# Band attention scores on the Vector engine: fused add, scale and row maximum per head row, key rotation moved into the score matmuls, and the Vector loop over bands unrolled

A Trainium2 kernel in raw Bass, reviewed for correctness before it was run.

## The reference

~~~python
import math
import jax, jax.numpy as jnp
from jax import lax
import numpy as np
D_MODEL = 1024
BATCH = 1
SEQ = 512
DEPTH = 1
DEC_BATCH = 1
DEC_SEQ = 64
PAST_LEN = 512
CHUNK = 64
SSM_WIDTH = D_MODEL
SSM_GROUP = 16
SSM_GROUPS = SSM_WIDTH // SSM_GROUP
SSM_STATE = 64
N_HEADS = 16
HEAD_DIM = 64
N_KV_HEADS = 4
Q_PER_KV = N_HEADS // N_KV_HEADS
ATT_WIDTH = N_HEADS * HEAD_DIM
KV_WIDTH = N_KV_HEADS * HEAD_DIM
WINDOW = 128
WIN_CHUNKS = WINDOW // CHUNK
N_MEM = 256
X_HEADS = 4
X_HEAD_DIM = D_MODEL // X_HEADS
X_WIDTH = X_HEADS * X_HEAD_DIM
D_FF = 4 * D_MODEL
EPS = 1e-6
NEG_INF = -1e30
OFF_Q = SSM_WIDTH
OFF_K = OFF_Q + ATT_WIDTH
OFF_V = OFF_K + KV_WIDTH
OFF_GS = OFF_V + KV_WIDTH
OFF_GA = OFF_GS + D_MODEL
IN_WIDTH = OFF_GA + D_MODEL
kernel_name = "hybrid_s5_swa_streaming_step"
def rmsnorm(x, g):
    x32 = x.astype(jnp.float32)
    y = x32 * lax.rsqrt(jnp.mean(x32 * x32, axis=-1, keepdims=True) + EPS) * g.astype(jnp.float32)
    return y.astype(x.dtype)
def cmul(ar, ai, br, bi):
    return ar * br - ai * bi, ar * bi + ai * br
def alibi_slopes():
    h = jnp.arange(1, N_HEADS + 1, dtype=jnp.float32)
    return jnp.exp2(-8.0 * h / N_HEADS)
def ssm_discretize(a_re, a_im, log_dt, b_re, b_im):
    dt = jnp.exp(log_dt.astype(jnp.float32))[:, None]
    ar = a_re.astype(jnp.float32)
    ai = a_im.astype(jnp.float32)
    mag = jnp.exp(dt * ar)
    abar_re = mag * jnp.cos(dt * ai)
    abar_im = mag * jnp.sin(dt * ai)
    den = ar * ar + ai * ai
    nr = abar_re - 1.0
    ni = abar_im
    f_re = (nr * ar + ni * ai) / den
    f_im = (ni * ar - nr * ai) / den
    br = b_re.astype(jnp.float32)
    bi = b_im.astype(jnp.float32)
    bbar_re, bbar_im = cmul(f_re[..., None], f_im[..., None], br, bi)
    return abar_re, abar_im, bbar_re, bbar_im
def scan_combine(e1, e2):
    a1r, a1i, b1r, b1i = e1
    a2r, a2i, b2r, b2i = e2
    ar, ai = cmul(a2r, a2i, a1r, a1i)
    br, bi = cmul(a2r, a2i, b1r, b1i)
    return ar, ai, br + b2r, bi + b2i
def ssm_block(u, h_re, h_im, disc, c_re, c_im):
    abar_re, abar_im, bbar_re, bbar_im = disc
    bsz, length = u.shape[0], u.shape[1]
    ug = u.reshape(bsz, length, SSM_GROUPS, SSM_GROUP)
    bu_re = jnp.einsum('blgk,gpk->blgp', ug, bbar_re)
    bu_im = jnp.einsum('blgk,gpk->blgp', ug, bbar_im)
    ah_re, ah_im = cmul(abar_re, abar_im, h_re, h_im)
    bu_re = bu_re.at[:, 0].add(ah_re)
    bu_im = bu_im.at[:, 0].add(ah_im)
    a_re = jnp.broadcast_to(abar_re, bu_re.shape)
    a_im = jnp.broadcast_to(abar_im, bu_im.shape)
    _, _, s_re, s_im = lax.associative_scan(scan_combine, (a_re, a_im, bu_re, bu_im), axis=1)
    y = (jnp.einsum('blgp,gkp->blgk', s_re, c_re.astype(jnp.float32))
         - jnp.einsum('blgp,gkp->blgk', s_im, c_im.astype(jnp.float32)))
    return y.reshape(bsz, length, SSM_WIDTH), s_re[:, -1], s_im[:, -1]
def ssm_prompt(u, disc, c_re, c_im):
    bsz, length = u.shape[0], u.shape[1]
    n_chunks = length // CHUNK
    ub = u.reshape(bsz, n_chunks, CHUNK, SSM_WIDTH).transpose(1, 0, 2, 3)
    h0 = jnp.zeros((bsz, SSM_GROUPS, SSM_STATE), jnp.float32)
    def step(carry, u_blk):
        y_blk, hr, hi = ssm_block(u_blk, carry[0], carry[1], disc, c_re, c_im)
        return (hr, hi), y_blk
    (h_re, h_im), y = lax.scan(step, (h0, h0), ub)
    return y.transpose(1, 0, 2, 3).reshape(bsz, length, SSM_WIDTH), h_re, h_im
def band_attention(q, k, v, key_valid, sinks):
    nq, ns = q.shape[2], k.shape[2]
    scores = jnp.einsum('bnqkrd,bnskd->bnkrqs', q, k).astype(jnp.float32) * (HEAD_DIM ** -0.5)
    dist = jnp.abs(WINDOW + jnp.arange(nq)[:, None] - jnp.arange(ns)[None, :]).astype(jnp.float32)
    slopes = alibi_slopes().reshape(N_KV_HEADS, Q_PER_KV)[:, :, None, None]
    scores = scores - slopes * dist
    scores = jnp.where(key_valid[None, :, None, None, None, :], scores, NEG_INF)
    sink = sinks.astype(jnp.float32).reshape(N_KV_HEADS, Q_PER_KV)[:, :, None, None]
    m = jnp.maximum(jnp.max(scores, axis=-1, keepdims=True), sink)
    p = jnp.exp(scores - m)
    denom = jnp.sum(p, axis=-1, keepdims=True) + jnp.exp(sink - m)
    probs = (p / denom).astype(v.dtype)
    return jnp.einsum('bnkrqs,bnskd->bnqkrd', probs, v)
def swa_prompt(q, k, v, sinks):
    bsz, length = q.shape[0], q.shape[1]
    n_chunks = length // CHUNK
    qb = q.reshape(bsz, n_chunks, CHUNK, N_KV_HEADS, Q_PER_KV, HEAD_DIM)
    def band(t):
        tp = jnp.pad(t, ((0, 0), (WINDOW, 0), (0, 0), (0, 0)))
        blocks = tp.reshape(bsz, n_chunks + WIN_CHUNKS, CHUNK, N_KV_HEADS, HEAD_DIM)
        return jnp.concatenate([blocks[:, w:w + n_chunks] for w in range(WIN_CHUNKS + 1)], axis=2)
    key_pos = jnp.arange(n_chunks)[:, None] * CHUNK - WINDOW + jnp.arange(WINDOW + CHUNK)[None, :]
    out = band_attention(qb, band(k), band(v), key_pos >= 0, sinks)
    return out.reshape(bsz, length, ATT_WIDTH), k[:, -WINDOW:], v[:, -WINDOW:]
def swa_sample(q, k, v, cache_k, cache_v, sinks):
    bsz, nq = q.shape[0], q.shape[1]
    kk = jnp.concatenate([cache_k, k], axis=1)
    vv = jnp.concatenate([cache_v, v], axis=1)
    qb = q.reshape(bsz, 1, nq, N_KV_HEADS, Q_PER_KV, HEAD_DIM)
    valid = jnp.ones((1, WINDOW + nq), dtype=bool)
    out = band_attention(qb, kk[:, None], vv[:, None], valid, sinks)
    return out.reshape(bsz, nq, ATT_WIDTH), kk[:, -WINDOW:], vv[:, -WINDOW:]
def cross_attention(h, mk, mv, w_xq, w_xo):
    bsz, length = h.shape[0], h.shape[1]
    q = (h @ w_xq).reshape(bsz, length, X_HEADS, X_HEAD_DIM)
    s = jnp.einsum('blhd,bmhd->bhlm', q, mk).astype(jnp.float32) * (X_HEAD_DIM ** -0.5)
    p = jax.nn.softmax(s, axis=-1).astype(mv.dtype)
    o = jnp.einsum('bhlm,bmhd->blhd', p, mv).reshape(bsz, length, X_WIDTH)
    return o @ w_xo
def layer_forward(x, lp, mem_kv, ssm_h, win_kv):
    bsz, length = x.shape[0], x.shape[1]
    h = rmsnorm(x, lp['norm_mix_pre'])
    z = h @ lp['w_in']
    u, q, k, v, g_s, g_a = jnp.split(z, [OFF_Q, OFF_K, OFF_V, OFF_GS, OFF_GA], axis=-1)
    q = q.reshape(bsz, length, N_HEADS, HEAD_DIM)
    k = k.reshape(bsz, length, N_KV_HEADS, HEAD_DIM)
    v = v.reshape(bsz, length, N_KV_HEADS, HEAD_DIM)
    disc = ssm_discretize(lp['ssm_a_re'], lp['ssm_a_im'], lp['ssm_log_dt'], lp['ssm_b_re'], lp['ssm_b_im'])
    u32 = u.astype(jnp.float32)
    if ssm_h is None:
        y_ssm, h_re, h_im = ssm_prompt(u32, disc, lp['ssm_c_re'], lp['ssm_c_im'])
        att, win_k, win_v = swa_prompt(q, k, v, lp['attn_sinks'])
    else:
        y_ssm, h_re, h_im = ssm_block(u32, ssm_h[0], ssm_h[1], disc, lp['ssm_c_re'], lp['ssm_c_im'])
        att, win_k, win_v = swa_sample(q, k, v, win_kv[0], win_kv[1], lp['attn_sinks'])
    y_ssm = jax.nn.gelu(y_ssm + lp['ssm_d'].astype(jnp.float32) * u32)
    y_ssm = (y_ssm * jax.nn.sigmoid(y_ssm @ lp['w_glu'])).astype(x.dtype)
    mixed = jax.nn.sigmoid(g_s) * (y_ssm @ lp['p_ssm']) + jax.nn.sigmoid(g_a) * (att @ lp['p_att'])
    x = x + rmsnorm(mixed @ lp['w_out'], lp['norm_mix_post'])
    h = rmsnorm(x, lp['norm_x_pre'])
    x = x + rmsnorm(cross_attention(h, mem_kv[0], mem_kv[1], lp['w_xq'], lp['w_xo']), lp['norm_x_post'])
    h = rmsnorm(x, lp['norm_ff_pre'])
    x = x + rmsnorm(jnp.square(jax.nn.relu(h @ lp['w_ff1'])) @ lp['w_ff2'], lp['norm_ff_post'])
    return x, (win_k, win_v, h_re, h_im)
def setup_inputs(seed: int = 0) -> dict:
    key = jax.random.key(seed)
    ks = iter(jax.random.split(key, 48))
    f32 = jnp.float32
    def nrm(shape, scale):
        return jax.random.normal(next(ks), shape, f32) * scale
    def gain():
        return 1.0 + nrm((DEPTH, D_MODEL), 0.05)
    a_im = jnp.pi * jnp.arange(SSM_STATE, dtype=f32)
    return {
        'x_prompt': nrm((BATCH, SEQ, D_MODEL), 1.0),
        'x_sample': nrm((DEC_BATCH, DEC_SEQ, D_MODEL), 1.0),
        'mem_prompt': nrm((BATCH, N_MEM, D_MODEL), 1.0),
        'cache_win_k': nrm((DEPTH, DEC_BATCH, WINDOW, N_KV_HEADS, HEAD_DIM), 1.0),
        'cache_win_v': nrm((DEPTH, DEC_BATCH, WINDOW, N_KV_HEADS, HEAD_DIM), 1.0),
        'state_ssm_re': nrm((DEPTH, DEC_BATCH, SSM_GROUPS, SSM_STATE), 0.3),
        'state_ssm_im': nrm((DEPTH, DEC_BATCH, SSM_GROUPS, SSM_STATE), 0.3),
        'cache_mem_k': nrm((DEPTH, DEC_BATCH, N_MEM, X_HEADS, X_HEAD_DIM), 1.0),
        'cache_mem_v': nrm((DEPTH, DEC_BATCH, N_MEM, X_HEADS, X_HEAD_DIM), 1.0),
        'norm_mix_pre': gain(),
        'norm_mix_post': gain(),
        'w_in': nrm((DEPTH, D_MODEL, IN_WIDTH), D_MODEL ** -0.5),
        'ssm_a_re': -0.5 + nrm((DEPTH, SSM_GROUPS, SSM_STATE), 0.01),
        'ssm_a_im': a_im + nrm((DEPTH, SSM_GROUPS, SSM_STATE), 0.01),
        'ssm_log_dt': jax.random.uniform(next(ks), (DEPTH, SSM_GROUPS), f32, math.log(1e-3), math.log(1e-1)),
        'ssm_b_re': nrm((DEPTH, SSM_GROUPS, SSM_STATE, SSM_GROUP), (2 * SSM_GROUP) ** -0.5),
        'ssm_b_im': nrm((DEPTH, SSM_GROUPS, SSM_STATE, SSM_GROUP), (2 * SSM_GROUP) ** -0.5),
        'ssm_c_re': nrm((DEPTH, SSM_GROUPS, SSM_GROUP, SSM_STATE), SSM_STATE ** -0.5),
        'ssm_c_im': nrm((DEPTH, SSM_GROUPS, SSM_GROUP, SSM_STATE), SSM_STATE ** -0.5),
        'ssm_d': nrm((DEPTH, SSM_WIDTH), 1.0),
        'w_glu': nrm((DEPTH, SSM_WIDTH, SSM_WIDTH), SSM_WIDTH ** -0.5),
        'attn_sinks': nrm((DEPTH, N_HEADS), 0.5),
        'p_ssm': nrm((DEPTH, SSM_WIDTH, D_MODEL), SSM_WIDTH ** -0.5),
        'p_att': nrm((DEPTH, ATT_WIDTH, D_MODEL), ATT_WIDTH ** -0.5),
        'w_out': nrm((DEPTH, D_MODEL, D_MODEL), D_MODEL ** -0.5),
        'norm_x_pre': gain(),
        'norm_x_post': gain(),
        'norm_mem': gain(),
        'w_xq': nrm((DEPTH, D_MODEL, X_WIDTH), D_MODEL ** -0.5),
        'w_xk': nrm((DEPTH, D_MODEL, X_WIDTH), D_MODEL ** -0.5),
        'w_xv': nrm((DEPTH, D_MODEL, X_WIDTH), D_MODEL ** -0.5),
        'w_xo': nrm((DEPTH, X_WIDTH, D_MODEL), X_WIDTH ** -0.5),
        'norm_ff_pre': gain(),
        'norm_ff_post': gain(),
        'w_ff1': nrm((DEPTH, D_MODEL, D_FF), D_MODEL ** -0.5),
        'w_ff2': nrm((DEPTH, D_FF, D_MODEL), D_FF ** -0.5),
    }
def reference(x_prompt, x_sample, mem_prompt, cache_win_k, cache_win_v, state_ssm_re, state_ssm_im,
              cache_mem_k, cache_mem_v, norm_mix_pre, norm_mix_post, w_in, ssm_a_re, ssm_a_im, ssm_log_dt,
              ssm_b_re, ssm_b_im, ssm_c_re, ssm_c_im, ssm_d, w_glu, attn_sinks, p_ssm, p_att, w_out,
              norm_x_pre, norm_x_post, norm_mem, w_xq, w_xk, w_xv, w_xo, norm_ff_pre, norm_ff_post,
              w_ff1, w_ff2):
    params = dict(norm_mix_pre=norm_mix_pre, norm_mix_post=norm_mix_post, w_in=w_in,
                  ssm_a_re=ssm_a_re, ssm_a_im=ssm_a_im, ssm_log_dt=ssm_log_dt, ssm_b_re=ssm_b_re,
                  ssm_b_im=ssm_b_im, ssm_c_re=ssm_c_re, ssm_c_im=ssm_c_im, ssm_d=ssm_d, w_glu=w_glu,
                  attn_sinks=attn_sinks, p_ssm=p_ssm, p_att=p_att, w_out=w_out,
                  norm_x_pre=norm_x_pre, norm_x_post=norm_x_post, norm_mem=norm_mem,
                  w_xq=w_xq, w_xk=w_xk, w_xv=w_xv, w_xo=w_xo,
                  norm_ff_pre=norm_ff_pre, norm_ff_post=norm_ff_post, w_ff1=w_ff1, w_ff2=w_ff2)
    bp = mem_prompt.shape[0]
    xp, xs = x_prompt, x_sample
    wkp, wvp, srp, sip, mkp, mvp = [], [], [], [], [], []
    wks, wvs, srs, sis = [], [], [], []
    for l in range(DEPTH):
        lp = {name: arr[l] for name, arr in params.items()}
        mm = rmsnorm(mem_prompt, lp['norm_mem'])
        mk = (mm @ lp['w_xk']).reshape(bp, N_MEM, X_HEADS, X_HEAD_DIM)
        mv = (mm @ lp['w_xv']).reshape(bp, N_MEM, X_HEADS, X_HEAD_DIM)
        xp, (k_p, v_p, hr_p, hi_p) = layer_forward(xp, lp, (mk, mv), None, None)
        ssm_h = (state_ssm_re[l].astype(jnp.float32), state_ssm_im[l].astype(jnp.float32))
        xs, (k_s, v_s, hr_s, hi_s) = layer_forward(xs, lp, (cache_mem_k[l], cache_mem_v[l]), ssm_h,
                                                  (cache_win_k[l], cache_win_v[l]))
        wkp.append(k_p); wvp.append(v_p); srp.append(hr_p); sip.append(hi_p)
        mkp.append(mk); mvp.append(mv)
        wks.append(k_s); wvs.append(v_s); srs.append(hr_s); sis.append(hi_s)
    y_prompt, y_sample = xp, xs
    win_k_prompt = jnp.stack(wkp)
    win_v_prompt = jnp.stack(wvp)
    ssm_re_prompt = jnp.stack(srp)
    ssm_im_prompt = jnp.stack(sip)
    mem_k_prompt = jnp.stack(mkp)
    mem_v_prompt = jnp.stack(mvp)
    win_k_sample = jnp.stack(wks)
    win_v_sample = jnp.stack(wvs)
    ssm_re_sample = jnp.stack(srs)
    ssm_im_sample = jnp.stack(sis)
    return (y_prompt, y_sample, win_k_prompt, win_v_prompt, ssm_re_prompt, ssm_im_prompt,
            mem_k_prompt, mem_v_prompt, win_k_sample, win_v_sample, ssm_re_sample, ssm_im_sample)
_drawn_inputs = setup_inputs
def setup_inputs(seed=0):
    import zlib
    import numpy as np
    out = dict(_drawn_inputs(seed))
    spreads = {}
    factors = {'ssm_a_re': 54.385, 'attn_sinks': 6.217}
    for name, (base, spread) in spreads.items():
        noise = np.random.default_rng([zlib.crc32(name.encode()), seed]).standard_normal(out[name].shape)
        drawn = base * np.exp(spread * noise) if base else spread * noise
        out[name] = __import__('jax').numpy.asarray(drawn.astype(out[name].dtype))
    for name, factor in factors.items():
        out[name] = (out[name] * factor).astype(out[name].dtype)
    return out
~~~

## The kernel before

This version passed the check below.

Parts that the change does not touch are left out, as marked.

~~~python
import math
from contextlib import ExitStack
import concourse.bass as bass
from concourse import mybir
F32 = mybir.dt.float32
F32R = mybir.dt.float32r
I32 = mybir.dt.int32
ACT = mybir.ActivationFunctionType
ALU = mybir.AluOpType
AX = mybir.AxisListType
P = 128
D = 1024
KT = D // P
TP, TS = 512, 64
TT = TP + TS
HT = TT // 2
EPS = 1e-6
NMEM = 256
CH = 64
NKV, HD = 4, 64
KV = NKV * HD
PAIRS = 32
SB = 4
NB = TT // SB
NBP = TP // SB
PB = 4
MAGIC = 1.5 * 2.0 ** 23
TWO_PI = 2 * math.pi
# ... lines 29 to 31 left out
T_Z, T_PATT, T_GLU, T_PSSM, T_WOUT = 0, 36, 44, 52, 60
T_XK, T_XV, T_XQ, T_XO, T_FF = 68, 76, 84, 92, 100
QUARTERS = 4
T_END = T_FF + 16 * QUARTERS
AHEAD = 3
SSM_SLABS = {m: list(range(12 + 3 * m, 15 + 3 * m)) for m in range(8)}
G_MIX_PRE, G_MIX_POST, G_X_PRE, G_X_POST, G_MEM, G_FF_PRE, G_FF_POST, G_D = range(8)
VEC_ROWS = ("norm_mix_pre", "norm_mix_post", "norm_x_pre", "norm_x_post", "norm_mem", "norm_ff_pre", "norm_ff_post",
            "ssm_d")
class Chain:
    def __init__(self, eng, sem):
        self.eng, self.sem, self.base, self.k, self.i, self.per = eng, sem, 0, 0, None, 0
    def __call__(self, ins):
        self.k += 1
        ins.then_inc(self.sem, 1)
        self.eng.wait_ge(self.sem, self.base + self.k + (0 if self.i is None else self.i * self.per))
    def enter(self, i, first, per):
        self.base += self.k - first * per
        self.k, self.i, self.per, self.first = 0, i, per, first
    def leave(self, end):
        assert self.k == self.per, (self.k, self.per)
        self.base += end * self.per
        self.k, self.i = 0, None
def build(nc, a):
    ds = bass.ds
    ctx = ExitStack()
    with ctx:
        def at(off, name, shape, dt=F32):
            with ExitStack() as s:
                if off:
                    s.enter_context(nc.sbuf_tensor(f"below_{name}", [P, off // 4], F32))
                return s.enter_context(nc.sbuf_tensor(name, shape, dt))
        X0 = 5120
        A0 = X0 + KT * TT * 4
        W0 = A0 + 2 * KT * TT * 4
        N0 = W0 + 10 * KT * P * 4
        Z0 = N0 + 5 * TT * 4
        S0 = Z0 + 20 * TT * 4
        ident = at(0, "ident", [P, P])
        ones = at(512, "ones", [P, P])
        gains = at(1024, "gains", [P, 64])
        eps = at(1280, "eps", [P, 1])
        halfpi = at(1312, "halfpi", [P, 1])
        sink = at(1344, "sink", [P, 8])
        cidx = at(1376, "cidx", [P, NB])
        cmask = at(1952, "cmask", [P, NB])
        fin = at(2528, "fin", [P, 2, PAIRS, 2])
        init = at(3040, "init", [P, 2, PAIRS])
        a4init = at(3296, "a4init", [P, 2, PAIRS])
        mstat = at(3552, "mstat", [P, 8])
        negm = at(3584, "negm", [P, 2, 8])
        den = at(3648, "den", [P, 2, 8])
        rden = at(3712, "rden", [P, 2, 8])
        esink = at(3776, "esink", [P, 2, 8])
        memss = at(3840, "memss", [P, 8])
        mxw = at(3872, "mxw", [P, 8])
        xss = at(3904, "xss", [P, 3, 8])
        rms = at(4032, "rms", [P, 2, 8])
        magic = at(4096, "magic", [P, 2])
        tst = at(4128, "tst", [P, 6, 5])
        nst = at(4256, "nst", [P, 8, 5])
        fold = at(4608, "fold", [P, P])
        aH = at(A0, "aH", [P, KT, TT], F32R)
        aL = at(A0 + KT * TT * 4, "aL", [P, KT, TT], F32R)
        wraw = [at(W0 + s * 4096, f"wraw{s}", [P, KT, P]) for s in range(2)] + [at(S0 + 32768, "wraw2", [P, KT, P])] + \
               [at(Z0 + 8 * TT * 4 + s * 4096, f"wraw{3 + s}", [P, KT, P]) for s in range(2)]
        wH = [at(W0 + (2 + s) * 4096, f"wH{s}", [P, KT, P], F32R) for s in range(4)]
        wL = [at(W0 + (6 + s) * 4096, f"wL{s}", [P, KT, P], F32R) for s in range(4)]
        sq = at(N0, "sq", [P, 2, TT])
        raw = at(N0 + 2 * TT * 4, "raw", [P, 2, TT])
        z = at(Z0, "z", [P, 20, TT])
        Q0 = Z0 + 8 * TT * 4
        q4 = at(Q0, "q4", [P, 4, TT // CH, 2 * CH])
        K0 = Z0 + 16 * TT * 4
        xin = at(Q0, "xin", [P, 5, D])
        xn = at(Z0, "xn", [P, 2, D])
        xsq = [at(X0 + i * 4096, f"xsq{i}", [P, D]) for i in range(4)] + [at(N0, "xsq4", [P, D])]
        craw = at(Q0 + 20480, "craw", [P, 2, 8, HD])
        st5 = at(Q0 + 24576, "st5", [PAIRS, 5, P])
        vecs = at(Q0 + 27136, "vecs", [64, P])
        off = [S0]
        def nxt(name, shape, dt=F32):
            n = 4
            for s in shape[1:]:
                n *= s
            r = at(off[0], name, shape, dt)
            off[0] += (n + 31) // 32 * 32
            return r
        btab = nxt("btab", [P, 2, 16, PAIRS])
# ... lines 121 to 124 left out
        gmix = at(S0 + 4096, "gmix", [P, D])
        dz = at(off[0], "dz", [P, 32, PAIRS])
        xt = nxt("xt", [P, 2, SB, P])
        toep = [nxt("toep0", [P, P])]
        rho = [nxt("rho0", [P, PB, NB])]
        prod = nxt("prod", [P, 2, PB, SB + 1, 16])
        braw = at(off[0], "braw", [PAIRS, 2, P, 16])
        rot = nxt("rot", [P, 4, PB, NB])
        hs = nxt("hs", [P, 2, PB, NB + 1])
        er, ei = ([nxt(f"{n}0", [P, PB, NB])] for n in ("er", "ei"))
        turns = nxt("turns", [P, PB, NB])
        assert off[0] <= S0 + 52700, off[0] - S0
        off[0] = X0
        zm.append(nxt("zm1", [P, 2, PB, SB + 1, 32]))
        zm.append(nxt("zm2", [P, 2, PB, SB + 1, 32]))
        toep.append(nxt("toep1", [P, P]))
        for n, l in (("rho", rho), ("er", er), ("ei", ei)):
            l.append(nxt(f"{n}1", [P, PB, NB]))
        assert off[0] <= A0
        fb = at(N0 + 4 * TT * 4, "fb", [P, 2, SB, PAIRS])
        npwi = at(N0 + 4 * TT * 4 + 1024, "npwi", [P, 5, PAIRS])
        thl = at(N0 + 4 * TT * 4 + 1664, "thl", [P, 3, PAIRS])
        earg = raw
        sc = [at(A0 + b * 6144, f"sc{b}", [P, 8, 192]) for b in range(2)]
        kx = at(A0 + 28672, "kx", [P, 2, TT])
        ksx = at(A0 + 28672 + 2 * TT * 4, "ksx", [P, 2, 192])
        off[0] = A0 + 12288
        vp = nxt("vp", [P, 9, KV])
        bias = nxt("bias", [P, 8, 192])
# ... lines 154 to 220 left out
        gp = ctx.enter_context(nc.psum_tensor("gp", [P, 4, 512], F32))
        sp_ = ctx.enter_context(nc.psum_tensor("sp", [P, 4, 512], F32))
        gates = nc.dram_tensor("gates_scratch", (16, P, TT), F32).ap()
        x2_away = nc.dram_tensor("x2_scratch", (P, 4, D), F32).ap()
# ... lines 225 to 231 left out
        def sem(name):
            return ctx.enter_context(nc.semaphore(name))
# ... lines 234 to 380 left out
        UNITS = ("h", 0, 1, 2, 3)
        FF2_BANK = ({"h": gp[:, 0, :], 0: sp_[:, 0, :], 1: sp_[:, 1, :], 2: sp_[:, 2, :], 3: sp_[:, 3, :]},
                    {"h": gp[:, 0, :], 0: gp[:, 1, :], 1: gp[:, 2, :], 2: gp[:, 3, :], 3: sp_[:, 0, :]})
        ROWS = (0, 1, "h", 2, 3)
        FIRST_HALF = {"h": gp[:, 0, :], 0: gp[:, 1, :], 1: gp[:, 2, :], 2: gp[:, 3, :], 3: sp_[:, 0, :]}
        OUT_BANK = ((FIRST_HALF, {0: sp_[:, 1, :], 1: sp_[:, 2, :], "h": sp_[:, 3, :], 2: gp[:, 2, :], 3: gp[:, 3, :]}),
                    (FIRST_HALF, {0: sp_[:, 1, :], 1: sp_[:, 2, :], "h": sp_[:, 3, :], 2: gp[:, 0, :], 3: gp[:, 1, :]}))
        FOLD_BANK = ((gp[0:TS, 1, :], gp[0:TS, 1, :]), (gp[0:TS, 2, :], gp[0:TS, 3, :]))
        T_OUT = (T_WOUT, T_XO)
        TURN_BANK = (sp_[:, 2:4], sp_[:, 2:4], sp_[:, 2:4], gp[:, 0:2])
        MIX_BANK = (gp[:, 0:2], sp_[:, 2:4], sp_[:, 0:2], sp_[:, 2:4])
        KV_BANK = [[gp[:, 2 * (n % 2) + m, :] for m in range(2)] for n in range(4)]
        FIRST = (gp[:, 0], gp[:, 2], gp[:, 3], gp[:, 1])
        SECOND = (sp_[:, 2], sp_[:, 3], sp_[:, 0], sp_[:, 1])
        ROW_BANKS = ({0: sp_[:, 0:2], 1: sp_[:, 0:2], "h": sp_[:, 2:4], 2: sp_[:, 0:2], 3: sp_[:, 2:4]},
                     {0: sp_[:, 0:2], 1: sp_[:, 2:4], "h": sp_[:, 0:2], 2: sp_[:, 2:4], 3: sp_[:, 0:2]})
        FF1_PAIR = [[None, None, None, None, "g1", "g0", "s", "g1"]] + [["s", "g0", "g1", "s", "g0", "g1", "s", "g1"]] * 3
        PAIR = {"g0": gp[:, 0:2], "g1": gp[:, 2:4], "s": sp_[:, 2:4]}
# ... lines 399 to 406 left out
        PRODUCTS = ("RA0", "T2", "T1", "RA1", "T3", "RB1", "T4")
        OPERANDS = ("T2", "T1", "RA", "T3", "RB1", "T4")
# ... lines 409 to 431 left out
        PAIR_BANK = ((sp_[:, 2, 0:HT], sp_[:, 3, 0:HT], sp_[:, 1, 0:HT], gp[:, 0, 0:HT]),
# ... lines 433 to 457 left out
        N_RAW = 16
        ACT_BEFORE = {T_Z: 0, T_PATT: 36, T_GLU: 36, T_PSSM: 44, T_XK: 44, T_XQ: 52}
        DVE_BEFORE = {T_Z: 0, T_PATT: 0, T_GLU: 8, T_PSSM: 8, T_WOUT: 16, T_XK: 16, T_XQ: 16, T_XO: 24, T_FF: 24}
        block = ctx.enter_context(nc.Block())
        @block.sync
        def _(sp):
# ... lines 464 to 490 left out
            with nc.allow_non_contiguous_dma(reason="16 sinks, once"):
                for j in range(2):
                    for par in range(2):
                        src = a["attn_sinks"][0].rearrange("(r j p) -> j p r", j=2, p=2)[j, par]
                        sp.dma_start(sink[64 * j:64 * j + 64, par::2], src.partition_broadcast(64)).then_inc(sink_loaded, 16)
            for n, win in enumerate(("k", "v")):
                sp.dma_start(a[f"win_{win}_sample"][0, 0, 0:64].rearrange("w h d -> w (h d)"),
# ... lines 498 to 610 left out
        def _(pool):
# ... lines 612 to 620 left out
            for j in range(2):
                r = slice(64 * j, 64 * j + 64)
                seq(g.iota(disti[r, :], pattern=[[-1, 192]], base=2 * CH, channel_multiplier=1))
            g.tensor_copy(dist[:], disti[:]).then_inc(dist_ready, 1)
            pool.wait_ge(dist_ready, 1)
            g.memset(xm[:], 0.0)
# ... lines 627 to 697 left out
            for half in range(2):
                there = slice(64 - 64 * half, 128 - 64 * half)
                g.tensor_copy(kx[64 * half:64 * half + 64], z[there, 16:18, :]).then_inc(kx_ready, 1)
                pool.wait_ge(kx_ready, half + 1)
            for par in range(2):
# ... lines 703 to 705 left out
            for half in range(2):
                there = slice(64 - 64 * half, 128 - 64 * half)
                g.tensor_copy(ksx[64 * half:64 * half + 64], ks[there]).then_inc(kx_ready, 1)
                pool.wait_ge(kx_ready, half + 3)
            for n in range(9):
                pool.wait_ge(rden_ready, n + 1)
                if n:
                    pool.wait_ge(inv_ps, n)
                g.tensor_copy(rdenx[:], rden[:, n % 2, :].unsqueeze(2).broadcast_to([P, 8, HD])).then_inc(rdenx_ready, 1)
            pool.wait_ge(x2_stored, 16)
            pool.wait_ge(xnr_ready, 10)
# ... lines 717 to 757 left out
        def _(act):
# ... lines 759 to 830 left out
            def whole_turns(m):
# ... lines 832 to 835 left out
                seq(last)
                s_.activation(turns[:], turns[:], ACT.Identity, bias=magic[:, 1:2]).then_inc(turns_ready, 1)
            def trig(m):
                act.wait_ge(earg_ready, m + 1)
# ... lines 840 to 845 left out
                s_.activation(earg[:, 1], earg[:, 1], ACT.Sin, scale=-math.pi, bias=halfpi[:, 0:1])
                s_.activation(earg[:, 0], earg[:, 0], ACT.Sin, scale=math.pi).then_inc(trig_ready, 1)
            for t in range(8):
                split_h(t + AHEAD, t + AHEAD)
# ... lines 850 to 856 left out
                if t == 1:
# ... lines 858 to 864 left out
                    act.wait_ge(st_cp, 2)
                    s_.activation(dz[:, 5], dz[:, 2], ACT.Exp).then_inc(disc_a, 1)
                if t == 2:
                    act.wait_ge(st_ps, 3)
                    s_.activation(btab[:].rearrange("p c k r -> p c (k r)"), sp_[:, 0:2, :], ACT.Copy).then_inc(st_cp, 1)
                    act.wait_ge(disc_v, 1)
                    s_.activation(dz[:, 10], dz[:, 6], ACT.Exp)
                    s_.activation(thl[:, 2], dz[:, 6], ACT.Exp, scale=4.0)
                    s_.activation(dz[:, 11], dz[:, 8], ACT.Sin, scale=0.5)
                    s_.activation(dz[:, 12], dz[:, 9], ACT.Sin, scale=-0.5, bias=halfpi[:, 0:1]).then_inc(disc_a, 1)
                if t >= 2:
                    evac_z(t, t)
# ... lines 877 to 908 left out
                    trig(m + 2)
            for t in range(8, 12):
                split_h(t + AHEAD, t + AHEAD)
                z_out(t)
                if t == 9:
                    xt_copy(0)
            trig(1)
            for m in range(8):
                ssm_step(m)
            for i in range(5):
                act.wait_ge(va_ps, i + 1)
                n = 2 if i < 4 else 1
                s_.activation(vp[:, 2 * i:2 * i + n, :],
                              gp[:, i % 4, 0:n * KV].rearrange("p (i c) -> p i c", i=n), ACT.Copy).then_inc(va_cp, 1)
            act.wait_ge(va_ps, 6)
            s_.activation(kout[:, 0, :], gp[:, 1, 0:KV], ACT.Copy)
            s_.activation(kout[0:TS, 1, :], gp[0:TS, 1, KV:2 * KV], ACT.Copy)
            s_.activation(ks[:, :, 0:128], gp[:, 2, 0:256].rearrange("p (h c) -> p h c", h=2), ACT.Copy)
            s_.activation(ks[:, :, 128:192], z[:, 16:18, TP:TT], ACT.Copy).then_inc(va_cp, 1)
            def soften(n, b, c0, half):
                if half == 0:
                    act.wait_ge(m_ready, n + 1)
                for i in range(4 * half, 4 * half + 4):
                    row = sc[b][:, i, :] if c0 < 128 else sc[b][:, i, 0:64] if i % 2 else sc[b][:, i, 128:192]
                    last = s_.activation(row, row, ACT.Exp, bias=negm[:, b, i:i + 1], scale=HD ** -0.5,
                                         accum_out=den[:, b, i:i + 1])
                if half:
                    last.then_inc(p_ready, 1)
                    s_.activation(esink[:, b, :], esink[:, b, :], ACT.Exp).then_inc(es_ready, 1)
            def band_step(n, b, wide=True, c0=0):
                for h in range(2):
                    if wide:
                        act.wait_ge(pt_ps, 2 * n + h + 1)
                        s_.activation(pta[b][:, 4 * h:4 * h + 4, :],
                                      sp_[:, 0, :].rearrange("p (i c) -> p i c", i=4), ACT.Copy).then_inc(pta_cp, 1)
                    if c0 is not None:
                        soften(n + 1, 1 - b, c0, h)
                act.wait_ge(inv_ps, n + 1)
                if not isinstance(n, int) or n:
                    act.wait_ge(att_done, n)
                s_.activation(inv[:].rearrange("p r c -> p (r c)"), sp_[:, 3, :], ACT.Copy).then_inc(inv_cp, 1)
            for half in range(2):
                soften(0, 0, 128, half)
            act.wait_ge(va_ps, 7)
            s_.activation(fout[:].rearrange("p (b i) c -> p b (i c)", b=2), sp_[0:PAIRS, 0:2, 0:2 * P], ACT.Copy).then_inc(va_cp, 1)
            band_step(0, 0, wide=False, c0=64)
            band_step(1, 1)
            with act.Fori(1, 3) as i:
                for b in range(2):
                    band_step(2 * i + b, b)
            band_step(6, 0)
            band_step(7, 1)
            band_step(8, 0, c0=None)
            act.wait_ge(att_done, 9)
            act.wait_ge(state_stored, 16 * 8)
# ... lines 964 to 993 left out
            def mem_norm(i):
                act.wait_ge(mem_loaded[i], 16)
                seq(s_.activation(memn[i][:], memr[i][:], ACT.Square, accum_out=memss[:, i:i + 1]))
                s_.activation(memss[:, 2 + i:3 + i], memss[:, i:i + 1], ACT.Sqrt, bias=eps[:, 0:1], scale=1.0 / D) \
                  .then_inc(mn_ready, 1)
            def mem_cut(i):
                act.wait_ge(mm_ps, i + 1)
                for k in range(KT):
                    last = s_.activation(mmH[:, k, i * P:(i + 1) * P], sp_[:, 2 + k // 4, (k % 4) * P:(k % 4 + 1) * P],
                                         ACT.Copy, scale=gains[:, 8 * G_MEM + k:8 * G_MEM + k + 1])
                last.then_inc(mmh_done, 1)
            def square_out(g, c, u, n):
# ... lines 1006 to 1010 left out
            def out_root(g, u, n):
                square_out(g, 1, u, n)
                s_.activation(stat(3, u), stat(1, u), ACT.Sqrt, bias=stat(2, u), scale=1.0 / D).then_inc(r3_ready, 1)
            def x2_root(g, u, n):
                act.wait_ge(x2_ready, 5 * g + n)
                rows = row_tokens(u)[1]
                s_.activation(ndump[g][0:rows], x_row(u), ACT.Square, accum_out=stat(5, u)).then_inc(ss4_ready, 1)
                act.wait_ge(ss4_ready, 5 * g + n)
                s_.activation(stat(6, u), stat(5, u), ACT.Sqrt, bias=eps[0:rows, 0:1], scale=1.0 / D).then_inc(r4_ready, 1)
            def rows_h(g, u, n):
                act.wait_ge(rows_ps, 5 * g + n)
# ... lines 1022 to 1167 left out
            def operand_h(q, p, name):
# ... lines 1169 to 1181 left out
                i, k0, k1 = operand_place(p, name)
                s_.activation(wH[i][:, k0:k1, :], operand_source(p, name), ACT.Copy).then_inc(wh_done, 1)
            def pair_square(q, p, e):
                j = 2 * p + e
# ... lines 1186 to 1203 left out
            def sum_h(i):
                act.wait_ge(sum_ready, max(i, 2))
                if i == 1:
                    act.wait_ge(gemm_done, T_FF + 8)
# ... lines 1208 to 1260 left out
        def _(dve):
# ... lines 1262 to 1318 left out
            v.tensor_copy(st5[:, 2, :].rearrange("r (g p) -> r g p", g=2),
                          dz[0:PAIRS, 31, 0:2].unsqueeze(2).broadcast_to([PAIRS, 2, 64])).then_inc(dt_ready, 1)
            def d(i):
                return dz[:, i]
            def tt(out, x0, x1, op):
                seq(v.tensor_tensor(out, x0, x1, op))
            for t in range(8):
                split_l(t + AHEAD, t + AHEAD)
                if t == 1:
# ... lines 1328 to 1336 left out
                    seq(v.tensor_copy(d(8), d(14)))
                    v.scalar_tensor_tensor(d(9), d(8), -1.0, d(8), ALU.mult, ALU.max).then_inc(disc_v, 1)
                    tt(d(14), d(0), d(0), ALU.mult)
                    tt(d(15), d(1), d(1), ALU.mult)
# ... lines 1341 to 1394 left out
            def b4(ap, m):
                return ap[:, ds(PB * m, PB)].unsqueeze(2)
            def turn_in(m):
                dve.wait_ge(v_ps, m + 1)
# ... lines 1399 to 1413 left out
            def scan_and_turn(m):
# ... lines 1415 to 1425 left out
                v.scalar_tensor_tensor(rot[:, 1], rot[:, 1], 2.0, ei[b][:], ALU.mult, ALU.mult)
                seq(v.tensor_tensor(rot[:, 3], rot[:, 3], er[b][:], ALU.mult))
                seq(v.tensor_tensor(hs[:, 1, :, 1:NB + 1], rot[:, 1], rot[:, 3], ALU.add))
                v.tensor_copy(fin[:, :, PB * m:PB * m + PB, 0:1], hs[:, :, :, NBP:NBP + 1])
                seq(v.tensor_copy(fin[:, :, PB * m:PB * m + PB, 1:2], hs[:, :, :, NB:NB + 1]))
                v.tensor_copy(hs[:, :, :, NBP:NBP + 1], init[:, :, PB * m:PB * m + PB].unsqueeze(3)).then_inc(h_ready, 1)
            def y_out(m):
                dve.wait_ge(y_ps, m + 1)
                u = z[:, m, :].rearrange("p (s c) -> p s c", s=SB)
                v.scalar_tensor_tensor(u, u, gains[:, 8 * G_D + m:8 * G_D + m + 1], y_slot, ALU.mult, ALU.add).then_inc(y_evac, 1)
            def ssm_step(m):
                t0 = SSM_SLABS[m][0] + AHEAD
                turn_in(m)
                split_l(t0, t0)
                scan_and_turn(m)
                split_l(t0 + 1, t0 + 1)
                split_l(t0 + 2, t0 + 2)
            for t in range(8, 12):
                split_l(t + AHEAD, t + AHEAD)
            dve.wait_ge(dist_ready, 1)
            seq(v.scalar_tensor_tensor(dist[:], dist[:], -1.0, dist[:], ALU.mult, ALU.max))
            for m in range(8):
                ssm_step(m)
            dve.wait_ge(gemm_done, T_PATT)
            seq(v.tensor_tensor(bias[:], dist[:].unsqueeze(1).broadcast_to([P, 8, 192]),
                                slope[:].unsqueeze(2).broadcast_to([P, 8, 192]), ALU.mult))
            dve.wait_ge(sink_loaded, 64)
            def score(n, b, c0):
                dve.wait_ge(s_ps, n + 1)
                if not isinstance(n, int) or n >= 2:
                    dve.wait_ge(pt_ps, 2 * n - 2)
                if c0 == 64:
                    dve.wait_ge(sc_cleared, 1)
                def four_rows(t):
                    return t.rearrange("p (b a) c -> p b a c", b=2)
                def keys(par, k0, k1, place):
                    raw_s = gp[:, 2 * par:2 * par + 2, 0:384].rearrange("p b (a c) -> p b a c", a=2)[:, :, :, k0:k1]
                    return v.tensor_tensor(four_rows(sc[b][:, par::2, place:place + k1 - k0]), raw_s,
                                           four_rows(bias[:, par::2, k0:k1]), ALU.add)
                keys(0, c0, 192, c0)
                if c0 < 128:
                    keys(1, c0, 128, 64 + c0)
                last = keys(1, 128, 192, 0)
                last.then_inc(s_read, 1)
                dve.wait_ge(s_read, n + 1)
                if c0 == 128:
                    v.reduce_max(mstat[:, 0::2], sc[b][:, 0::2, 128:192], axis=AX.X)
                    seq(v.reduce_max(mstat[:, 1::2], sc[b][:, 1::2, 0:64], axis=AX.X))
                else:
                    seq(v.reduce_max(mstat[:], sc[b][:], axis=AX.X))
                seq(v.scalar_tensor_tensor(mxw[:], mstat[:], HD ** -0.5, sink[:], ALU.mult, ALU.max))
                v.tensor_tensor(esink[:, b, :], sink[:], mxw[:], ALU.subtract)
                v.tensor_scalar(negm[:, b, :], mxw[:], -1.0, None, ALU.mult).then_inc(m_ready, 1)
            def band_step(n, b, narrow=True, ahead=True):
                dve.wait_ge(es_ready, n + 1)
                seq(v.tensor_tensor(den[:, b, :], den[:, b, :], esink[:, b, :], ALU.add))
                v.reciprocal(rden[:, b, :], den[:, b, :]).then_inc(rden_ready, 1)
                if narrow:
                    dve.wait_ge(pt_ps, 2 * n + 2)
                    v.tensor_copy(ptb[b][:].rearrange("p r c -> p (r c)"), sp_[:, 1, :]).then_inc(ptb_cp, 1)
                if ahead:
                    score(n + 2, b, 0)
                dve.wait_ge(inv_cp, n + 1)
                dve.wait_ge(o_ps, n + 1)
                v.tensor_tensor(q4[:, :, ds(n, 1), :].rearrange("p r o c -> p r (o c)"),
                                sp_[:, 2, :].rearrange("p (r c) -> p r c", r=4), inv[:], ALU.mult).then_inc(att_done, 1)
            score(0, 0, 128)
            y_out(7)
            score(1, 1, 64)
            band_step(0, 0)
            band_step(1, 1)
            with dve.Fori(1, 3) as i:
                seq.enter(i, 1, 6)
                for b in range(2):
                    band_step(2 * i + b, b)
            seq.leave(3)
            band_step(6, 0)
            band_step(7, 1, ahead=False)
            band_step(8, 0, ahead=False)
            dve.wait_ge(state_stored, 16 * 8)
            for k in range(KT):
                cut_l(aL[:, k, :].rearrange("p (n q) -> p n q", q=CH), att_slab(k), aH[:, k, :].rearrange("p (n q) -> p n q", q=CH))
            for j in range(8):
                split_l(T_PATT + j + AHEAD, j + AHEAD)
                natural = "p (c s) -> p c s"
                if j:
                    cut_l(bL[:, j, :].rearrange(natural, s=SB), by_time(z[:, j, :]), bH[:, j, :].rearrange(natural, s=SB))
                dve.wait_ge(gsig_ready, j + 1)
                dve.wait_ge(gemm_done, T_PATT + j + 1)
                v.tensor_tensor(halves(m1[:, j, :]), result(j), halves(gsig[:, j % 2]), ALU.mult).then_inc(evac_dve, 1)
                if j == 0:
                    cut_l(bL[:, j, :].rearrange(natural, s=SB), by_time(z[:, j, :]), bH[:, j, :].rearrange(natural, s=SB))
            for j in range(8):
                split_l(T_GLU + j + AHEAD, j + AHEAD)
                dve.wait_ge(evac_act, ACT_BEFORE[T_GLU] + j + 1)
                dve.wait_ge(in_l, n_in[0])
                v.tensor_tensor(sq[:, j % 2].rearrange(natural, s=SB), raw[:, j % 2].rearrange(natural, s=SB), by_time(z[:, j, :]),
                                ALU.mult).then_inc(raw_ready, 1)
                cut_l(aL[:, j, :], sq[:, j % 2], aH[:, j, :])
            for j in range(8):
                split_l(T_PSSM + j + AHEAD, j + AHEAD)
# ... lines 1527 to 1540 left out
            def mem_cut(i):
                dve.wait_ge(mmh_done, i + 1)
                for k in range(KT):
                    c = slice(i * P, (i + 1) * P)
                    last = v.scalar_tensor_tensor(mmL[:, k, c], sp_[:, 2 + k // 4, (k % 4) * P:(k % 4 + 1) * P],
                                                  gains[:, 8 * G_MEM + k:8 * G_MEM + k + 1], mmH[:, k, c],
# ... lines 1547 to 1621 left out
            def head_max(h):
# ... lines 1623 to 1625 left out
                seq(v.reduce_max(mxw[:, 0:4].rearrange("p (b i) -> p b i", b=2),
                                 sp_[:, 0:2, :].rearrange("p b (i c) -> p b i c", i=2), axis=AX.X))
                v.tensor_scalar(negm[:, h % 2, 0:4], mxw[:, 0:4], -1.0 / 16, None, ALU.mult).then_inc(xm_ready, 1)
            def sample_max():
                dve.wait_ge(xs_ps, 5)
                seq(v.reduce_max(mxw[:, 4:6], gp[:, 2, :].rearrange("p (i c) -> p i c", i=2), axis=AX.X))
                v.tensor_scalar(negm[:, 0, 4:6], mxw[:, 4:6], -1.0 / 16, None, ALU.mult).then_inc(xm_ready, 1)
            def head_norm(h):
                dve.wait_ge(xp_ready, h + 1)
                seq(v.reciprocal(rden[:, h % 2, 0:4], den[:, h % 2, 0:4]))
                v.tensor_tensor(pch[:], pch[:], rden[:, h % 2, 0:4].unsqueeze(2).broadcast_to([P, 4, NMEM]), ALU.mult).then_inc(xn_ready, 1)
            def sample_norm():
                dve.wait_ge(xp_ready, 5)
                seq(v.reciprocal(rden[:, 0, 4:6], den[:, 0, 4:6]))
                v.tensor_tensor(pcs[:], pcs[:], rden[:, 0, 4:6].unsqueeze(2).broadcast_to([P, 2, NMEM]), ALU.mult).then_inc(xn_ready, 1)
            def turned_l(h):
                dve.wait_ge(xpt_cp, h + 1)
# ... lines 1643 to 1734 left out
            def operand_l(q, p, name):
                dve.wait_ge(wh_done, operand_at(q, p, name))
                i, k0, k1 = operand_place(p, name)
                v.tensor_tensor(wL[i][:, k0:k1, :], operand_source(p, name), wH[i][:, k0:k1, :], ALU.subtract).then_inc(wl_done, 1)
            def pair_low(q, p, e):
                j = 2 * p + e
# ... lines 1741 to 1797 left out
            for q in range(QUARTERS):
# ... lines 1799 to 1820 left out
                for j in range(0 if q else 8):
# ... lines 1822 to 1825 left out
                    if q == 0 and j < 4:
                        v.tensor_scalar(raw[:, j % 2, 0:256], FIRST[j][:, 0:256], 0.0, None, ALU.max)
                        v.tensor_scalar(raw[:, j % 2, 256:TT], SECOND[j][:, 0:320], 0.0, None, ALU.max).then_inc(evac_dve, 1)
                    else:
                        v.tensor_scalar(halves(raw[:, j % 2]), pair(q, j), 0.0, None, ALU.max).then_inc(evac_dve, 1)
                    if q or j:
                        split_l(t + AHEAD, j + AHEAD)
# ... lines 1833 to 1856 left out
        def _(pe):
# ... lines 1858 to 1933 left out
            def table(m):
# ... lines 1935 to 1945 left out
                for h in range(2):
                    for c in range(2):
                        for j in range(PB):
                            last = mm(sp_[32 * j:32 * j + 32, h, T0:T0 + 64], xm[:, c, SB - 1, j, :],
                                      zm[m % 3][:, c, j, 2 * h:2 * h + 2, :].rearrange("p s k -> p (s k)"),
                                      start=(c == 0), stop=(c == 1), tile_position=(0, 32 * j))
                last.then_inc(tab_ps, 1)
            def inputs(m):
# ... lines 1954 to 1956 left out
                for c in range(2):
                    for q in range(SB):
                        for j in range(PB):
                            r = slice(32 * j, 32 * j + 32)
                            last = mm(sp_[:, j, c * NB:(c + 1) * NB], xt[r, c, q, :], z[r, m, q * NB:(q + 1) * NB],
                                      start=(q == 0), stop=(q == SB - 1), tile_position=(32 * j, 0))
                last.then_inc(v_ps, 1)
            def outputs(m):
# ... lines 1965 to 1970 left out
                for q in range(SB):
                    for c in range(2):
                        for j in range(PB):
                            mm(y(q, j), zm[m % 3][:, c, j, q + 1, :], hs[:, c, j, 0:NB], start=(c == 0), stop=False,
                               tile_position=(0, 32 * j))
                for q in range(SB):
                    for n in range(q + 1):
                        for j in range(PB):
                            r = slice(32 * j, 32 * j + 32)
                            last = mm(y(q, j), toep[m % 2][r, 32 * n:32 * n + 32], z[r, m, (q - n) * NB:(q - n + 1) * NB],
                                      start=False, stop=(n == q), tile_position=(32 * j, 32 * j))
                last.then_inc(y_ps, 1)
            z_slab(8, 0)
            z_slab(9, 1)
            table(0)
            z_slab(10, 2)
            z_slab(11, 3)
            inputs(0)
            def band_scores(n, b, c0, keys):
                pe.wait_ge(kx_ready, 4 if n == 8 else 2)
                if n >= 1:
                    pe.wait_ge(s_read, n)
                for kv in range(4):
                    for par in range(2):
                        r = slice(64 * par, 64 * par + 64)
                        i = 4 * par + kv
                        last = mm(gp[:, i // 2, (i % 2) * 192 + c0:(i % 2) * 192 + 192],
                                  q4[r, kv, n], keys(kv, par)[r], start=True, stop=True)
                last.then_inc(s_ps, 1)
            def k_keys(n, c0):
                c = slice(CH * n - 2 * CH + c0, CH * n + CH)
                return lambda kv, par: (z[:, 16 + kv // 2, c] if kv % 2 == par else kx[:, kv // 2, c])
            def sample_keys(kv, par):
                return (ks if kv % 2 == par else ksx)[:, kv // 2, :]
            def ssm_step(m):
                a, b, c = SSM_SLABS[m]
                z_slab(a, a)
                if m:
                    outputs(m - 1)
                z_slab(b, b)
                if m < 7:
                    table(m + 1)
                z_slab(c, c)
                if m < 7:
                    inputs(m + 1)
            for m in range(8):
                ssm_step(m)
            pe.wait_ge(evac_act, T_PATT)
            for i in range(9):
                if i % 2 == 0 and i >= 8:
                    pe.wait_ge(va_cp, i // 2 - 3)
                n = P if i < 8 else TS
                for h in range(2):
                    last = tr(gp[0:n, (i // 2) % 4, (i % 2) * KV + h * P:(i % 2) * KV + (h + 1) * P],
                              z[:, 18 + h, CH * i:CH * i + n], ident[:])
                    if i == 8:
                        last = mm(gp[TS:P, 0, h * P:(h + 1) * P], z[:, 18 + h, 0:CH], ident[:], start=True, stop=True, tile_position=(0, 64))
                if i % 2 or i == 8:
                    last.then_inc(va_ps, 1)
# ... lines 2030 to 2039 left out
            def spread_inverse(n, b):
                pe.wait_ge(rdenx_ready, n + 1)
                if n >= 1:
                    pe.wait_ge(att_done, n)
                for kv in range(4):
                    last = tr(sp_[:, 3, kv * P:(kv + 1) * P], rdenx[:, 2 * kv:2 * kv + 2, :].rearrange("p a d -> p (a d)"), ident[:])
                last.then_inc(inv_ps, 1)
            def band_step(n, b, wide, v_wide, v_narrow, scores):
                pe.wait_ge(p_ready, n + 1)
                if n >= 1:
                    pe.wait_ge(ptb_cp, n)
                for h in range(2):
                    if h and scores:
                        scores()
                    if wide and (n > 1 or h):
                        pe.wait_ge(pta_cp, 2 * n - 2 + h)
                    for kv in (2 * h, 2 * h + 1):
                        for par in range(2):
                            if wide:
                                q = 2 * (kv % 2) + par
                                last = tr(sp_[:, 0, q * P:(q + 1) * P], sc[b][:, 2 * kv + par, 64 * par:64 * par + P], ident[:])
                    for kv in (2 * h, 2 * h + 1):
                        both = sc[b][:, 2 * kv:2 * kv + 2, :].rearrange("p a c -> p (a c)")
                        last = tr(sp_[:, 1, kv * P:(kv + 1) * P], both[:, P:2 * P], ident[:])
                    last.then_inc(pt_ps, 1)
                spread_inverse(n, b)
# ... lines 2066 to 2141 left out
            def fold_half(g, c):
# ... lines 2143 to 2146 left out
                pe.wait_ge(ss0_ready, 5 * g + used)
                mm(FOLD_BANK[g][c], fold[:, 0:TS], half_s[g][c][:], start=True, stop=True).then_inc(fold_ps, 1)
            def turn_row(g, u, n):
                pe.wait_ge(xnr_ready, 5 * g + n)
# ... lines 2151 to 2382 left out
            EV = DVE_BEFORE[T_FF]
# ... lines 2384 to 2446 left out
            def fold_rows(c):
                pe.wait_ge(fold_ready, 1)
                pe.wait_ge(ff2_evac, 35 if c == 0 else 36)
                mm(sp_[0:TS, 2 + c, :], fold[:, 0:TS], oh[:, 0, :] if c == 0 else s1h[:], start=True, stop=True).then_inc(fold_ps, 1)
            def ff2(q, c):
                if c == 0:
# ... lines 2453 to 2491 left out
_INS = ["x_prompt", "x_sample", "mem_prompt", "cache_win_k", "cache_win_v", "state_ssm_re", "state_ssm_im",
# ... lines 2493 to 2496 left out
_OUTS = [("y_prompt", (1, 512, 1024)), ("y_sample", (1, 64, 1024)), ("win_k_prompt", (1, 1, 128, 4, 64)),
# ... lines 2498 to 2501 left out
def kernel(**inputs):
# ... lines 2503 to 2507 left out
    for name in _INS:
        arr = np.ascontiguousarray(inputs[name])
        arrays[f"in_{name}"] = arr
        aps[name] = nc.dram_tensor(f"in_{name}", arr.shape, mybir.dt.from_np(arr.dtype), kind="ExternalInput").ap()
    for name, shape in _OUTS:
        aps[name] = nc.dram_tensor(f"out_{name}", shape, F32, kind="ExternalOutput").ap()
# ... lines 2514 to 2517 left out
~~~

## The change

The change replaces the three bias additions and the separate maximum steps with one `tensor_tensor_reduce` per head row. Each writes the scaled, biased row and takes its maximum together with the sink straight into `mxw`. For this the score matmuls write odd-parity rows to PSUM already rotated by 64 keys, and `bias` is built in the same rotated order, so each row is read without a second placement. The Exp in `soften` drops its scale, `mstat` goes away, and the Vector engine's loop over bands becomes straight-line code.

~~~diff
--- before.py
+++ after.py
@@ -77,9 +77,8 @@
         cmask = at(1952, "cmask", [P, NB])
         fin = at(2528, "fin", [P, 2, PAIRS, 2])
         init = at(3040, "init", [P, 2, PAIRS])
         a4init = at(3296, "a4init", [P, 2, PAIRS])
-        mstat = at(3552, "mstat", [P, 8])
         negm = at(3584, "negm", [P, 2, 8])
         den = at(3648, "den", [P, 2, 8])
         rden = at(3712, "rden", [P, 2, 8])
         esink = at(3776, "esink", [P, 2, 8])
@@ -929,9 +928,9 @@
                 if half == 0:
                     act.wait_ge(m_ready, n + 1)
                 for i in range(4 * half, 4 * half + 4):
                     row = sc[b][:, i, :] if c0 < 128 else sc[b][:, i, 0:64] if i % 2 else sc[b][:, i, 128:192]
-                    last = s_.activation(row, row, ACT.Exp, bias=negm[:, b, i:i + 1], scale=HD ** -0.5,
+                    last = s_.activation(row, row, ACT.Exp, bias=negm[:, b, i:i + 1],
                                          accum_out=den[:, b, i:i + 1])
                 if half:
                     last.then_inc(p_ready, 1)
                     s_.activation(esink[:, b, :], esink[:, b, :], ACT.Exp).then_inc(es_ready, 1)
@@ -1446,35 +1445,31 @@
             seq(v.scalar_tensor_tensor(dist[:], dist[:], -1.0, dist[:], ALU.mult, ALU.max))
             for m in range(8):
                 ssm_step(m)
             dve.wait_ge(gemm_done, T_PATT)
-            seq(v.tensor_tensor(bias[:], dist[:].unsqueeze(1).broadcast_to([P, 8, 192]),
-                                slope[:].unsqueeze(2).broadcast_to([P, 8, 192]), ALU.mult))
+            for par, k0, k1, place in ((0, 0, 192, 0), (1, 0, 128, 64), (1, 128, 192, 0)):
+                last = v.tensor_tensor(bias[:, par::2, place:place + k1 - k0],
+                                       dist[:, k0:k1].unsqueeze(1).broadcast_to([P, 4, k1 - k0]),
+                                       slope[:, par::2].unsqueeze(2).broadcast_to([P, 4, k1 - k0]), ALU.mult)
+            seq(last)
             dve.wait_ge(sink_loaded, 64)
             def score(n, b, c0):
                 dve.wait_ge(s_ps, n + 1)
                 if not isinstance(n, int) or n >= 2:
                     dve.wait_ge(pt_ps, 2 * n - 2)
                 if c0 == 64:
                     dve.wait_ge(sc_cleared, 1)
-                def four_rows(t):
-                    return t.rearrange("p (b a) c -> p b a c", b=2)
-                def keys(par, k0, k1, place):
-                    raw_s = gp[:, 2 * par:2 * par + 2, 0:384].rearrange("p b (a c) -> p b a c", a=2)[:, :, :, k0:k1]
-                    return v.tensor_tensor(four_rows(sc[b][:, par::2, place:place + k1 - k0]), raw_s,
-                                           four_rows(bias[:, par::2, k0:k1]), ALU.add)
-                keys(0, c0, 192, c0)
-                if c0 < 128:
-                    keys(1, c0, 128, 64 + c0)
-                last = keys(1, 128, 192, 0)
+                for i in range(8):
+                    row, off = sc[b][:, i, :], (i // 2 % 2) * 192
+                    raw_s, near = gp[:, 2 * (i % 2) + i // 4, off:off + 192], bias[:, i, :]
+                    if c0 == 64 and i % 2:
+                        row, raw_s, near = (t.rearrange("p (u c) -> p u c", c=64)[:, 0::2, :] for t in (row, raw_s, near))
+                    elif c0:
+                        c = slice(0, 64) if i % 2 else slice(c0, 192)
+                        row, raw_s, near = row[:, c], raw_s[:, c], near[:, c]
+                    last = v.tensor_tensor_reduce(row, raw_s, near, HD ** -0.5, sink[:, i:i + 1], ALU.add, ALU.max, mxw[:, i:i + 1])
                 last.then_inc(s_read, 1)
                 dve.wait_ge(s_read, n + 1)
-                if c0 == 128:
-                    v.reduce_max(mstat[:, 0::2], sc[b][:, 0::2, 128:192], axis=AX.X)
-                    seq(v.reduce_max(mstat[:, 1::2], sc[b][:, 1::2, 0:64], axis=AX.X))
-                else:
-                    seq(v.reduce_max(mstat[:], sc[b][:], axis=AX.X))
-                seq(v.scalar_tensor_tensor(mxw[:], mstat[:], HD ** -0.5, sink[:], ALU.mult, ALU.max))
                 v.tensor_tensor(esink[:, b, :], sink[:], mxw[:], ALU.subtract)
                 v.tensor_scalar(negm[:, b, :], mxw[:], -1.0, None, ALU.mult).then_inc(m_ready, 1)
             def band_step(n, b, narrow=True, ahead=True):
                 dve.wait_ge(es_ready, n + 1)
@@ -1493,14 +1488,10 @@
             y_out(7)
             score(1, 1, 64)
             band_step(0, 0)
             band_step(1, 1)
-            with dve.Fori(1, 3) as i:
-                seq.enter(i, 1, 6)
-                for b in range(2):
-                    band_step(2 * i + b, b)
-            seq.leave(3)
-            band_step(6, 0)
+            for n in range(2, 7):
+                band_step(n, n % 2)
             band_step(7, 1, ahead=False)
             band_step(8, 0, ahead=False)
             dve.wait_ge(state_stored, 16 * 8)
             for k in range(KT):
@@ -1993,10 +1984,12 @@
                 for kv in range(4):
                     for par in range(2):
                         r = slice(64 * par, 64 * par + 64)
                         i = 4 * par + kv
-                        last = mm(gp[:, i // 2, (i % 2) * 192 + c0:(i % 2) * 192 + 192],
-                                  q4[r, kv, n], keys(kv, par)[r], start=True, stop=True)
+                        off, there = (i % 2) * 192, keys(kv, par)[r]
+                        for k0, k1 in ((max(c0, 0), P), (P, 192)) if par and c0 < P else ((c0, 192),):
+                            last = mm(gp[:, i // 2, off + (k0 + 64 * par) % 192:off + (k0 + 64 * par) % 192 + k1 - k0],
+                                      q4[r, kv, n], there[:, k0 - c0:k1 - c0], start=True, stop=True)
                 last.then_inc(s_ps, 1)
             def k_keys(n, c0):
                 c = slice(CH * n - 2 * CH + c0, CH * n + CH)
                 return lambda kv, par: (z[:, 16 + kv // 2, c] if kv % 2 == par else kx[:, kv // 2, c])
~~~

## The check

The check is the build for the chip, then a run in the instruction-level simulator with its race detector on. The run must end, and the outputs must be finite and agree with the reference within bounds. The ways it can end:

A. it passes
B. a data race: two accesses to the same memory (SBUF, PSUM or DRAM) that nothing orders, a PSUM bank conflict among them
C. a semaphore race: a wait that different increments can meet, or an increment or clear that is not ordered with a wait and can change what the wait sees
D. deadlock or hang: instructions wait on each other for ever, whether the build finds the cycle, the simulator stops, or the run times out
E. NaN or inf turns up in an output or on the way
F. wrong values: finite, but they differ from the reference by more than the check allows
G. a read of memory that was never written or still holds another tile's data, or an access out of bounds
H. the build refuses the kernel: no space, an operand or instruction that the hardware rules do not allow, or a check of the builder such as low-precision accumulation
I. the chip stops the program with an error

## The review, before the run

**Row and bank mapping.** PE writes head `(par, kv)` with `i = 4*par + kv`, so the bank is `2*par + kv//2` and the offset is `(kv%2)*192`. The Vector engine reads row `i = 2*kv + par` from bank `2*(i%2) + i//4` at offset `(i//2 % 2)*192`. These agree for all eight rows. Parity 0 uses banks 0 and 1 and parity 1 uses banks 2 and 3, so two row tiles never write one bank.

**Rotation, by width.**
- `c0=0`, odd rows: keys 0:128 go to columns 64:192 and keys 128:192 to `(128+64)%192 = 0`, so 0:64. The full row is read.
- `c0=64`, odd rows: keys 64:128 go to 128:192 and the rest to 0:64. The read takes blocks `[:, 0::2, :]` of three, which are 0:64 and 128:192. Even rows write and read 64:192.
- `c0=128`: odd rows write and read 0:64, even rows 128:192.
- `there[:, k0 - c0:k1 - c0]` stays inside the `192-c0` key columns.
- `bias` uses the same placement table `((0,0,192,0),(1,0,128,64),(1,128,192,0))`. Its three writes are disjoint and fill all 192 columns, and `seq(last)` follows the last.

No unwritten PSUM column is read. Each score matmul starts and stops its own group. The Trainium skill's "PSUM — Partial Sum Buffer" says a starting matmul clears written bits over the bank but leaves data, so the extra matmul per odd row is harmless.

**Numerics.** Previously Exp took `0.125*(raw+bias) - max`. Now the row holds `(raw+bias)*0.125`, `mxw` is `max(row, sink)`, and Exp has no scale. This is equivalent if `tensor_tensor_reduce` scales after `op0` and takes `scalar` as the reduction's start. Scaling only `in0` would make ALiBi eight times too strong. At n=1 the cleared part of `sc[1]` no longer enters the maximum. Exp still reads it, ordered by `sc_cleared` and then `m_ready`. A large negative fill still gives zero.

**Semaphores.**
- `s_read` rises once per band, on the eighth in-order reduction. PE waits `s_read >= n` before overwriting `gp`.
- The self-wait `dve.wait_ge(s_read, n + 1)` covers all eight `mxw` columns before `esink` and `negm` read them.
- Steps 2 to 6 replace loop steps 2 to 5 plus 6. Waits are absolute in n, and `seq` counts statically, one per step, so dropping `seq.enter`/`seq.leave` is consistent.
- For `sc[b]` reuse, `score(n+2)` waits `pt_ps >= 2n+2`, both transpose halves of step n.

**Names and space.** `off` and `c` are local to `score` and `band_scores`, so the allocator's `off` list is untouched. Removing `mstat` frees 32 bytes and moves nothing. One PSUM input per Vector instruction is respected, and all operands start at partition 0.

**Least trusted place: reuse of `mxw`.** `score(0)` ends with `esink` and `negm` reading `mxw`. `score(1)` now writes `mxw` in its first instruction. Formerly its `s_read` self-wait and a `seq` came before that write. Only `y_out(7)` and waits on `y_ps`, `s_ps` and `sc_cleared` lie between, and none of these visibly follows `m_ready`.

This is a write after read on one in-order engine. The skill's "VectorE: DVE Perf Modes" describes the next op waiting for the pipe to drain and reports stale data only for read-after-write. The older code does guard such cases, as with the `seq` on the `fin` copy before `hs` is overwritten, so a strict detector could object. An order through PE is possible if the hidden code evacuates `y` before the n=1 scores. Later bands have the `seq` on `den` in between.

A smaller doubt is whether the builder accepts an access pattern as `scalar`.

A 52%, B 27%, C 1%, D 2%, E 2%, F 5%, G 1%, H 9%, I 1%.

Forecast: A

## The result

The version failed with a data race.

~~~text
RaceCondition: Single-core race (core 0)
WRITE(mxw) without proper synchronization with prior op READ(mxw) which is DVE instruction #344, but this WRITE is only synchronized with DVE instructions through #342.
Prior Instruction I-3442 : DVE TensorScalarPtr out=[dt.float32@negm_set:[[16, 128], [1, 8]]] in=[dt.float32@mxw_set:[[8, 128], [1, 8]], -1] op0=AluOpType.mult reverse0=False op1=AluOpType.bypass reverse1=False apply_transpose=False is_tensor_scalar_addr=False is_scalar_tensor_tensor=False is_tensor_tensor_scan=False negate_second_output=False  update:S[m_ready]++1
Current Instruction I-3447 : DVE TENSOR_TENSOR_REDUCE_ADD_MAX wait:S[sc_cleared]>=1 out=[dt.float32@sc1_set+64:[[1536, 128], [1, 128]], dt.float32@mxw_set:[[8, 128], [1, 1]]] in=[dt.float32@gp_set+64:[[2048, 128], [1, 128]], dt.float32@bias_set+64:[[1536, 128], [1, 128]], dt.float32@sink_set:[[8, 128], [1, 1]], 0.125] isa_opcode=174 verify=True op_name=TENSOR_TENSOR_REDUCE_ADD_MAX rd1_en=True subdim=0 shape=CustomDveShape.TTSS imm2=0.0 row=1 perf_max=0 stateful=False 
~~~

## The repair

A later version passed the same check. Against the failing version:

~~~diff
--- before.py
+++ after.py
@@ -1452,18 +1452,20 @@
                                        slope[:, par::2].unsqueeze(2).broadcast_to([P, 4, k1 - k0]), ALU.mult)
             seq(last)
             dve.wait_ge(sink_loaded, 64)
             def score(n, b, c0):
                 dve.wait_ge(s_ps, n + 1)
                 if not isinstance(n, int) or n >= 2:
                     dve.wait_ge(pt_ps, 2 * n - 2)
                 if c0 == 64:
                     dve.wait_ge(sc_cleared, 1)
+                if n:
+                    dve.wait_ge(m_ready, n)
                 for i in range(8):
                     row, off = sc[b][:, i, :], (i // 2 % 2) * 192
                     raw_s, near = gp[:, 2 * (i % 2) + i // 4, off:off + 192], bias[:, i, :]
                     if c0 == 64 and i % 2:
                         row, raw_s, near = (t.rearrange("p (u c) -> p u c", c=64)[:, 0::2, :] for t in (row, raw_s, near))
                     elif c0:
                         c = slice(0, 64) if i % 2 else slice(c0, 192)
                         row, raw_s, near = row[:, c], raw_s[:, c], near[:, c]
                     last = v.tensor_tensor_reduce(row, raw_s, near, HD ** -0.5, sink[:, i:i + 1], ALU.add, ALU.max, mxw[:, i:i + 1])
~~~

## Why

**The fault.** `score` keeps its row maxima in one buffer, `mxw` (`[P, 8]`), shared by all bands. At the end of each call two Vector instructions read it:

`v.tensor_tensor(esink[:, b, :], sink[:], mxw[:], ALU.subtract)`
`v.tensor_scalar(negm[:, b, :], mxw[:], -1.0, None, ALU.mult).then_inc(m_ready, 1)`

The next call must not write `mxw` before both are known to be done.

Before the change this held without a dedicated wait. `mxw` was written late in `score`, by the `scalar_tensor_tensor` after `dve.wait_ge(s_read, n + 1)` and a `seq` on `reduce_max`. Those waits are met by instructions of the current call, which come after the previous call's reads on the same engine.

The change writes `mxw` from each of the eight `tensor_tensor_reduce` instructions, ahead of the `s_read` self-wait. The guard now comes after the write it used to precede.

**How the message arises.** The straight-line order is `score(0, 0, 128)`, `y_out(7)`, `score(1, 1, 64)`. The prior instruction is `score(0)`'s `tensor_scalar` into `negm`, DVE #344. Counting back in code order, #343 is the `esink` subtraction, and #342 is the eighth reduction, which raises `s_read`. The self-wait in `score(0)` therefore orders the engine through #342.

The current instruction writes `sc1_set+64` over 128 columns, with `mxw_set` and `sink_set` at offset 0. That is row 0 of `score(1)`.

Between the two, the engine waits on `y_ps`, `s_ps` and `sc_cleared`. Of the Tensor-engine waits printed in `band_scores` before the n=1 scores, the one on a Vector-engine semaphore is `pe.wait_ge(s_read, n)`, which also proves only #342. Nothing covers #343 and #344, as the tool's "only synchronized with DVE instructions through #342" says.

From `score(2)` on, `band_step` runs `seq(v.tensor_tensor(den...))` first. Its completion follows the earlier reads, so on the visible code only `score(1)` is exposed.

**The repair.** It adds two lines before the reductions: `if n:` and `dve.wait_ge(m_ready, n)`. `m_ready` rises once per `score`, on the second of the two reads. The value `n` therefore means that `score(n-1)` has finished reading, and the `esink` read before it in engine order is covered too.

This is a real wait on the last reader, so it cures the ordering and does more than quiet the check. For n of 2 and above it appears redundant with the `seq`. A wait at n=1 only, or a second half of `mxw` chosen by `b`, should also serve; both are not run.

**Not involved.** The rotated score matmuls, the rearranged `bias`, the dropped Exp scale and the unrolled loop have no part in the fault. The repair leaves them all as they were, and the repaired version passes the check with them in place.

**Not settled.** The failing run stopped at this race, so it shows nothing about the values it would have produced.

## On a chip

Harm on a chip is unlikely but not excluded by anything shown. The Trainium skill's "VectorE: DVE Perf Modes" reports stale data for a same-engine read after write, while this is a write after an 8-element read with the whole `y_out(7)` instruction between; the page also says a next op that is not held starts earlier than the drained pipe, and gives no measurement for write after read between two instructions. That the checker may be the only party to object is an inference from that page and from the code order.

## The review in hindsight

The review named the exact cause and still chose A, at 52% against 27% for B. Under "reuse of `mxw`" it identified the readers, the first writer in `score(1)`, the lost guard and the waits in between, and said that none of them "visibly follows `m_ready`".

It then softened the finding twice. "This is a write after read on one in-order engine" treated engine order as probable cover. Yet the next sentences cited the kernel's own guard, `seq(v.tensor_copy(fin...))` before `hs` is overwritten. The kernel that passed did not lean on engine order there.

"An order through PE is possible if the hidden code evacuates `y` before the n=1 scores" was stated as a condition, but it gave weight to a favourable path in code not printed. The one visible path could be counted: `pe.wait_ge(s_read, n)` with n=1 is met by the eighth reduction, two instructions before the last read of `mxw`. The left-out lines could have held another path, so certainty was not available, but the printed evidence pointed to B.

The doubt about `scalar` taking an access pattern was closed by the run: the reported instruction carries `sink_set` as an input. The walk through rows, rotation and widths is consistent with the repaired version passing unchanged there.

## What to carry to other kernels

When several instructions are fused into one, list every buffer the fused instruction now writes and check that the wait which used to precede each write still does. A semaphore raised by the producer of a buffer proves nothing about its later readers; for reuse, check that something orders the new write after every reader, as the repair's wait on `m_ready` does here. Check the first trips of a software pipeline separately, since waits that protect the steady state may not have run yet. In this run the check's race detector did not accept issue order on one engine as protection for a write after a read.
